# A change to a kernel

A Trainium2 kernel in raw Bass. Each change is traced through the code before it is run; then its result is given, and at the end why.

## The inputs

From the reference program:

~~~python
D_MODEL = 1024
BATCH = 1
SEQ = 256
DEPTH = 2
SSM_GROUP = 16
SSM_GROUPS = 32
SSM_WIDTH = SSM_GROUP * SSM_GROUPS
SSM_STATE = 64
N_HEADS = 8
HEAD_DIM = 64
V_DIM = 2 * HEAD_DIM
QK_WIDTH = N_HEADS * 2 * HEAD_DIM
ATTN_WIDTH = N_HEADS * V_DIM
Q_BLOCK = 128
ROPE_THETA = 10000.0
IN_COLS = SSM_WIDTH + 2 * QK_WIDTH + ATTN_WIDTH + 2 * D_MODEL
SPLITS = [SSM_WIDTH,
          SSM_WIDTH + QK_WIDTH,
          SSM_WIDTH + 2 * QK_WIDTH,
          SSM_WIDTH + 2 * QK_WIDTH + ATTN_WIDTH,
          SSM_WIDTH + 2 * QK_WIDTH + ATTN_WIDTH + D_MODEL]
D_FF = 2816
N_EXPERTS = 8
TOP_K = 2
N_DENSE = (DEPTH + 1) // 2
N_MOE = DEPTH // 2
EPS = 1e-6
SUBLN_EPS = 1e-5
kernel_name = 'hybrid_s5_diffattn_moe_trunk'
~~~

The reference program's inputs, by name, type and shape:

~~~text
x: float32 [1, 256, 1024]
positions: int32 [1, 256]
mix_norm: float32 [2, 1024]
w_in: float32 [2, 1024, 5632]
ssm_lambda_re: float32 [2, 32, 64]
ssm_lambda_im: float32 [2, 32, 64]
ssm_log_dt: float32 [2, 32]
ssm_b_re: float32 [2, 32, 64, 16]
ssm_b_im: float32 [2, 32, 64, 16]
ssm_c_re: float32 [2, 32, 16, 64]
ssm_c_im: float32 [2, 32, 16, 64]
ssm_d: float32 [2, 32, 16]
w_glu: float32 [2, 512, 512]
b_glu: float32 [2, 512]
lambda_q1: float32 [2, 64]
lambda_k1: float32 [2, 64]
lambda_q2: float32 [2, 64]
lambda_k2: float32 [2, 64]
subln: float32 [2, 128]
w_proj_ssm: float32 [2, 512, 1024]
w_proj_attn: float32 [2, 1024, 1024]
w_out: float32 [2, 1024, 1024]
ffn_norm: float32 [2, 1024]
dense_w_gate: float32 [1, 1024, 2816]
dense_w_up: float32 [1, 1024, 2816]
dense_w_down: float32 [1, 2816, 1024]
router_w: float32 [1, 1024, 8]
moe_w_gate: float32 [1, 8, 1024, 2816]
moe_w_up: float32 [1, 8, 1024, 2816]
moe_w_down: float32 [1, 8, 2816, 1024]
final_norm: float32 [1024]
~~~

## The kernel

This version passes the check below. Parts that the changes do not touch are left out, as marked.

~~~python
import math
from contextlib import ExitStack
import numpy as np
import concourse.bass as bass
from concourse import mybir
F32 = mybir.dt.float32
F32R = mybir.dt.float32r
BF16 = mybir.dt.bfloat16
I32 = mybir.dt.int32
U32 = mybir.dt.uint32
ALU = mybir.AluOpType
ACT = mybir.ActivationFunctionType
# ... lines 13 to 29 left out
EPS, SUB_EPS = 1e-6, 1e-5
DOUBLINGS = [1 << n for n in range(6)]
PROLOGUE = False
NEG = -1.0e30
MAX_ROUNDS = EXPERTS + 3
TWO_PI_HI, TWO_PI_MID = 6.28125, 0.0019350051879882812
TWO_PI_LO = 2 * math.pi - TWO_PI_HI - TWO_PI_MID
ROUND = 12582912.0
PI_IN = 3.1415925
SLOT = 2048
SEG = 33
NRAW, NW, AHEAD = 4, 3, 2
LEAD = 48
RAW_POS = [i % 4 if i < 24 else (i - 24) % 3 for i in range(SEG)]
RAW_USES = [RAW_POS.count(p) for p in range(NRAW)]
GROUP_BLOCK = 512
BLOCK_COUNT = 18
U_BLOCK, GLU, GA1, PS0, PA0, WO0 = 0, 10, 11, 12, 14, 16
PAIR_OF = [0, 1, 0, 1, 0, 1, 0, 0, 0, 3, 0, 3, 0, 3, 1, 0, 3, 1]
LATE_SLOTS = [(GLU, 0, 1), (GA1, 0, 2), (GA1, 1, 2), (PA0, 0, 2), (PS0, 0, 1), (PS0 + 1, 0, 1), (PA0, 1, 2),
              (PA0 + 1, 0, 2), (PA0 + 1, 1, 2), (WO0, 0, 2), (WO0 + 1, 0, 2), (WO0, 1, 2), (WO0 + 1, 1, 2)]
EVAC_BY_ACT = {0, 5, 6, 7, 8, 9, 10, 11}
# ... lines 52 to 57 stand in the diff
BU_AT = {7: 0, 9: 1, 11: 2, 13: 3}
STATES_AT = {s + 1: b for s, b in BU_AT.items()}
Y_AT = {s + 2: b for s, b in BU_AT.items()}
GELU_AT = {s + 3: b for s, b in BU_AT.items()}
Z_LANDED_AT = 19
SETUP_MID = {5: [("bT", 2), ("bT", 3)]}
SETUP_TAIL = {4: [("bT", 0), ("bT", 1)], 5: [("tT", 0)]}
FFN_SETUP = {4: ([("bT", 0), ("bT", 1)], [("bT", 2), ("bT", 3)]), 6: ([("tT", 0)], [])}
def block_column(b):
    return (b - PS0 if b < PA0 else b - PA0 if b < WO0 else b - WO0) * 512
def lam_init(l):
    return 0.8 - 0.6 * math.exp(-0.3 * l)
FFN_SLOTS = [("g", 0), ("u", 0)]
for _j in range(NJ - 1):
    FFN_SLOTS += [("g", _j + 1), ("u", _j + 1), ("d", _j)]
FFN_SLOTS += [("d", NJ - 1)]
FFN_AT = {what: i for i, what in enumerate(FFN_SLOTS)}
NB = 6
ROUND_SLOTS = [(w, 0, h) for w in "gu" for h in range(2)]
ROUND_SLOTS += [("g", 1, 0), ("g", 1, 1), ("u", 1, 0), ("u", 1, 1)]
for _j in range(2, NB - 1):
    ROUND_SLOTS += [("g", _j, 0), ("d", 2 * _j - 4, 0), ("g", _j, 1), ("d", 2 * _j - 3, 0), ("u", _j, 0), ("u", _j, 1)]
# ... lines 80 to 104 left out
def mixer_mid(l, s):
    todo = list(SETUP_MID.get(s, [])) if l == 0 else []
    if s in (6, 8, 10, 12):
        todo.append(("qkT", (s - 4) // 2))
    if 0 <= s - 15 < HEADS:
        todo.append(("scores", s - 15))
    if 0 <= s - 16 < HEADS:
        todo.append(("wT", s - 16))
    if s == 30:
        todo.append(("mT", 1))
    return todo
def mixer_tail(l, s):
    todo = list(SETUP_TAIL.get(s, [])) if l == 0 else []
    if 0 <= s - 16 < HEADS:
        todo.append(("o", s - 16))
    if 0 <= s - 17 < HEADS:
        todo.append(("oT", s - 17))
    if s in BU_AT:
        todo.append(("bu", BU_AT[s]))
    if s in Y_AT:
        todo.append(("y", Y_AT[s]))
# ... lines 126 to 134 stand in the diff
                TR.append((_l, _w, _h))
            if _w in ("qkT", "mT"):
                TR += [(_l, _w, 2 * _h), (_l, _w, 2 * _h + 1)]
    TR += [(_l, "h2", g) for g in range(4)]
    if _l == 0:
        TR += [(1, _w, _h) for _j in FFN_SETUP for _part in FFN_SETUP[_j] for _w, _h in _part]
    TR += [] if _l == 0 else [(1, "logitsT", 0), (1, "logits", 0), (1, "places", 0)]
TR_AT = {what: n for n, what in enumerate(TR)}
ROUND_TR = ["ST0", "ST1"] + [f"act{j}" for j in range(NB)]
def block_width(j):
    return 512 if j < NB - 1 else FF - 512 * (NB - 1)
def trunk(nc, t):
    ctx = ExitStack()
    with ctx:
        here = [(nc.sbuf_base + 63) // 64 * 64]
        def at(name, shape, dt, addr):
            return nc.alloc_sbuf_tensor_at(name, list(shape), dt, offset=addr)
        def size(shape, dt):
            n = 2 if dt == BF16 else 4
            for s in shape[1:]:
                n *= s
# ... lines 156 to 280 left out
        S = at("select", [P, NT, P], BF16, a_hT + 12288)
# ... lines 282 to 354 left out
        PS = ctx.enter_context(nc.psum_tensor("psum", [P, 8, 512], F32))
# ... lines 356 to 368 left out
        s_of, s_ss, s_rstd, s_xn = sem("out_times_gain"), sem("norm_sum"), sem("norm_rstd_ready"), sem("x_normed_ready")
        s_gr, s_xf, s_ft = sem("gain_row_landed"), sem("x_summed"), sem("dense_down_written")
        s_tr, s_thi = sem("tr_written"), sem("tr_hi_taken")
        s_trf = [sem("tr_free_even"), sem("tr_free_odd")]
# ... lines 373 to 394 left out
        TR0 = len(TR)
# ... lines 396 to 402 left out
        def used(seg, i, r=None):
# ... lines 404 to 407 left out
                if h == n - 1:
                    return s_acc, 2 * (BLOCK_COUNT * (seg // 2) + blk + 1)
                mine = sum(1 for k in range(i + 1) if slot_block(k)[1] != slot_block(k)[2] - 1)
                return s_used, (0 if seg == 0 else USED_MIX + USED_FFN) + mine
            if seg == 1:
                kind, j = FFN_SLOTS[i]
                if kind == "u":
                    return s_gu, j + 1
                if (kind, j) == ("d", NJ - 1):
                    return s_ft, 4
                return s_used, USED_MIX + sum(1 for k in range(i + 1) if FFN_SLOTS[k][0] != "u")
            if i in LAST_UP:
                return s_gu, r * NB + (GU0 + LAST_UP.index(i) + 1)
            mine = sum(1 for k in range(i + 1) if k not in LAST_UP)
            return s_used, r * USED_ROUND + (USED0 + mine)
        def nslot(seg, i, r=None):
            return seg * SEG + i if seg < 3 else r * SEG + (3 * SEG + i)
        def by_lag(a):
            return a[:, :, :, :].rearrange("p j c k -> p (c k) j")
        def by_block(a):
            return a[:, :, :].rearrange("p c (k j) -> p (c k) j", j=LAGS)
        def gate_bank(j):
# ... lines 430 to 436 stand in the diff
                return s_trf[n % 2], n // 2 + 1
            return s_trf[n % 2], r * (R_TR // 2) + (n // 2 + 1)
        def raw_of(seg, i):
            p = (RAW_POS if seg < 3 else ROUND_POS)[i]
            return raw[:, p, :] if p < NRAW else rawx[:, 0, :]
# ... lines 442 to 448 stand in the diff
                a = (p + 2) % NW * SLOT + (LEAD if stationary(seg, i) else 0)
                return wh[:, a:a + SLOT], wl[:, a:a + SLOT]
            return whx[p - NW][:, 0, :], wlx[p - NW][:, 0, :]
        def landed(seg, i, r=None):
            if seg < 3:
                p = RAW_POS[i]
                return s_raw[p], 16 * (seg * RAW_USES[p] + RAW_POS[:i + 1].count(p))
            p = ROUND_POS[i]
            n = (3 * RAW_USES[p] if p < NRAW else 0) + ROUND_POS[:i + 1].count(p)
            return s_raw[p], r * (16 * ROUND_USES[p]) + 16 * n
        def act_split(act, seg, i, r=None, ahead=False):
            s, val = landed(seg, i, r)
            act.wait_ge(s, val + 16 * ROUND_USES[ROUND_POS[i]] if ahead else val)
            if seg == 3 and (r is not PROLOGUE):
                back = before_in(ROUND_POS, i)
                if ahead:
                    s, val = used(3, back + SEG, r)
                elif back >= 0:
                    s, val = used(3, back, r)
                else:
                    s, val = used(3, back + SEG, r)
# ... lines 470 to 477 left out
        def dve_split(dve, seg, i, r=None, ahead=False):
# ... lines 479 to 504 left out
        def _(sp):
# ... lines 506 to 538 left out
            def shift_direct(l):
                sp.wait_ge(s_tmz, l + 1)
                sp.wait_ge(*freed(TR_AT[l, "tT", 0]))
# ... lines 542 to 545 left out
            for seg in range(3):
                for i in range(SEG):
# ... lines 548 to 553 left out
                    if (seg, i) == (1, 5):
                        sp.wait_ge(s_xn, 8)
# ... lines 556 to 612 left out
        def _(pool):
# ... lines 614 to 637 left out
            for l in range(DEPTH):
                if l == 1:
                    pool.wait_ge(s_xn, 8)
# ... lines 641 to 672 left out
        def _(act):
# ... lines 674 to 688 left out
            def norm_hi(l, which, groups=range(4)):
                for g in groups:
                    n = TR_AT[l, ("h1", "h2")[which], g]
                    q, kh = g // 2, g % 2
                    act.wait_ge(s_tr, n + 1)
                    nc.scalar.activation(hTh[:, 4 * kh:4 * kh + 4, q * P:(q + 1) * P],
                                         bank(norm_bank(l, which, g)).rearrange("p (k n) -> p k n", n=P), ACT.Copy).then_inc(s_thi, 1)
            def trig():
                act.wait_ge(s_q1, 1)
                nc.scalar.activation(s5m[:, :, :], q1[:, :, :], ACT.Exp).then_inc(s_trig, 1)
                act.wait_ge(s_ang, 1)
                NA = NT * 32
                own.do(nc.scalar.activation(sinT[:, :, :], angr[:, 0:NA].rearrange("p (t f) -> p t f", t=NT), ACT.Sin))
                nc.scalar.activation(s5s[:, :, :], angr[:, NA:].rearrange("p (l q) -> p l q", l=DEPTH), ACT.Sin).then_inc(s_trig, 1)
                own.do(nc.scalar.activation(cosT[:, :, :], angk[:, 0:NA].rearrange("p (t f) -> p t f", t=NT), ACT.Sin))
                nc.scalar.activation(s5c[:, :, :], angk[:, NA:].rearrange("p (l q) -> p l q", l=DEPTH), ACT.Sin).then_inc(s_trig, 1)
            def setup_taken(l, w, h):
                n = TR_AT[l, w, h]
                act.wait_ge(s_tr, n + 1)
                b = bank(4 + n % 2)
                if w == "bT":
                    i = nc.scalar.activation(Bt[:, h // 2, 8 * (h % 2):8 * (h % 2) + 8, :].rearrange("p q n -> p (q n)"), b, ACT.Copy)
                else:
                    i = nc.scalar.activation(TS[:, :, :].rearrange("p q n -> p (q n)"), b[:, 0:PAIRS * GCH], ACT.Copy)
                i.then_inc(s_trf[n % 2], 1)
            act_split(act, 0, 0)
# ... lines 715 to 721 stand in the diff
                    act.wait_ge(s_lams, 1)
# ... lines 723 to 729 stand in the diff
                            act.wait_ge(s_acc, 2 * B0 + q + 1)
                            nc.scalar.activation(uS[:, :, 2 * q:2 * q + 2, :].rearrange("p i c k -> p i (c k)"),
                                                 bank(q).rearrange("p (n i) -> p i n", i=LAGS), ACT.Copy).then_inc(s_accA, 1)
                    if s == 21:
                        for c in range(CT):
                            act.wait_ge(s_acc, 2 * (B0 + GLU) + c // 2 + 1)
                            i = nc.scalar.activation(glt[:, c, :], bank(2 * PAIR_OF[GLU] + c // 2)[:, (c % 2) * 256:(c % 2 + 1) * 256],
                                                     ACT.Tanh, scale=0.5, bias=bglu[:, l, c:c + 1])
                            if c % 2:
                                i.then_inc(s_accA, 1)
                    if s in (12, 14):
                        b = 5 + (s - 12) // 2
                        for q in range(NT):
                            act.wait_ge(s_acc, 2 * (B0 + b) + q + 1)
                            nc.scalar.activation(v[:, q, (b - 5) * 512:(b - 4) * 512],
                                                 bank(2 * PAIR_OF[b] + q), ACT.Copy).then_inc(s_accA, 1)
                    if s in (16, 18, 20, 23):
                        b = {16: 7, 18: 8, 20: 9, 23: GA1}[s]
                        dst, col = (gs, ga)[b >= 9], b in (8, GA1)
                        if s == 16:
                            act.wait_ge(s_rot, QUADS * (l + 1))
# ... lines 751 to 754 left out
                    if 0 <= s - 18 < HEADS:
# ... lines 756 to 760 left out
                        nc.scalar.activation(yBh[:, h, :], bank(4 + n % 2)[:, 0:256], ACT.Copy,
                                             scale=subg[:, l:l + 1]).then_inc(s_thi, 1)
                    if 0 <= s - 17 < HEADS:
                        act.wait_ge(*freed(TR_AT[l, "o", s - 17]))
# ... lines 765 to 810 left out
                    if s in (28, 30):
                        for g in (s - 28, s - 27):
                            n = TR_AT[l, "mT", g]
                            act.wait_ge(s_tr, n + 1)
                            nc.scalar.activation(hTh[:, 2 * g:2 * g + 2, :],
                                                 bank(4 + n % 2).rearrange("p (k n) -> p k n", k=2), ACT.Copy,
                                                 scale=0.5).then_inc(s_thi, 1)
# ... lines 818 to 821 left out
                norm_hi(l, 1, [0, 1])
                norm_sum(1, 1, (s_accV, ACCV_L * (l + 1)), outsq[1])
                norm_hi(l, 1, [2, 3])
                if l == 1:
                    act.wait_ge(s_ss, 16)
                    act.dma_start(gfin[:, :], t["final_norm"].rearrange("(o d) -> o d", o=1).to_broadcast([P, D])).then_inc(s_gf, 16)
                if l == 0:
                    split_ahead(act_split, act, seg, SEG - 1)
                    for j in range(NJ):
                        if j < NJ - 1:
                            split_ahead(act_split, act, 1, FFN_AT["g", j + 1] - AHEAD)
                            split_ahead(act_split, act, 1, FFN_AT["u", j + 1] - AHEAD)
                        act.wait_ge(*used(1, FFN_AT["g", j]))
                        if j:
                            act.wait_ge(s_act, j)
                        nc.scalar.activation(sg[:, :], bank(gate_bank(j)), ACT.Silu).then_inc(s_sg, 1)
                        for w, h in FFN_SETUP.get(j - 1, ([], []))[0]:
                            setup_taken(1, w, h)
                        split_ahead(act_split, act, 1, FFN_AT["d", j] - AHEAD)
                        act.wait_ge(s_act, j + 1)
                        nc.scalar.activation(aTh[:, j % 2], act_t[:, :].rearrange("p (k n) -> p k n", k=2),
                                             ACT.Copy).then_inc(s_thi, 1)
                        for w, h in FFN_SETUP.get(j - 1, ([], []))[1]:
                            setup_taken(1, w, h)
# ... lines 846 to 854 stand in the diff
                act_split(act, 3, i, PROLOGUE)
            def hs_hi(b, g):
                nc.scalar.activation(hsh[:, 4 * g:4 * g + 4, :], b.rearrange("p (k n) -> p k n", n=P), ACT.Copy).then_inc(s_hsh, 1)
            act.wait_ge(s_lg, 1)
            nc.scalar.activation(den[:, :], ex2[:, :], ACT.Exp).then_inc(s_lg, 1)
            act.wait_ge(*(s_xn, 16))
            for q in range(NT):
                nc.scalar.activation(xnh[:, q, :], xn[:, q, :], ACT.Copy).then_inc(s_xh, 1)
            for g in range(2):
                act.wait_ge(s_hsw, g + 1)
                hs_hi(bank(2 + g), g)
            act.wait_ge(s_route, 1)
            rounds = act.value_load(rI[0:1, 0:1], min_val=EXPERTS, max_val=MAX_ROUNDS)
            def act_round(r, first):
                def written(name):
                    n = TR0 + ROUND_TR.index(name)
                    act.wait_ge(s_tr, r * R_TR + (n + 1))
                    return bank(4 + n % 2)
                def act_hi(j):
                    b, n = written(f"act{j}"), block_width(j)
                    nc.scalar.activation(bTh[:, j % 2, 0:n // P, :], b[:, 0:n].rearrange("p (k n) -> p k n", n=P),
                                         ACT.Copy).then_inc(s_thi, 1)
                for i in range(SEG):
# ... lines 878 to 883 left out
                    if first and i in MID_AT:
                        q = MID_AT.index(i)
# ... lines 886 to 889 left out
                    if i in LAST_UP:
                        j = LAST_UP.index(i)
# ... lines 892 to 905 left out
        def _(dve):
            own = Own(dve, s_dve)
            V = nc.vector
            def times_gain(n, q, c, ready=None):
                cs = slice(c * 512, (c + 1) * 512)
                if (q, c) == (0, 0):
                    dve.wait_ge(s_gr, 16 * (n + 1))
                if ready:
                    dve.wait_ge(*ready)
                own.do(V.tensor_tensor(xn[:, q, cs], x[:, q, cs], grow[:, cs], ALU.mult))
            def row_scale(n, q):
                dve.wait_ge(s_rstd, NT * n + q + 1)
                own.settle()
                for c in range(2):
                    cs = slice(c * 512, (c + 1) * 512)
                    V.tensor_scalar(xn[:, q, cs], xn[:, q, cs], rstd[:, q:q + 1], None, ALU.mult).then_inc(s_xn, 1)
# ... lines 922 to 1052 left out
                cr, ci = (Craw[:, c].rearrange("p q (o n) -> p q o n", o=1).to_broadcast([P, PAIRS, LAGS, GCH]) for c in range(2))
                pr, pi = (lamC[:, c, :, ls].rearrange("p d (q o) -> p q d o", o=1).to_broadcast([P, PAIRS, LAGS, GCH])
                          for c in range(2))
                if part == 0:
                    own.do(V.tensor_tensor(x1, cr, pr, ALU.mult))
                    own.do(V.tensor_tensor(x2, ci, pi, ALU.mult))
                    own.settle()
                    own.do(V.tensor_tensor(Ere[:, :, 1:LAGS + 1, :], x1, x2, ALU.subtract))
                    own.settle()
                    return
                own.do(V.tensor_tensor(x1, cr, pi, ALU.mult))
                own.do(V.tensor_tensor(x2, ci, pr, ALU.mult))
                own.settle()
                own.do(V.tensor_tensor(x1, x1, x2, ALU.add))
                own.settle()
                V.tensor_scalar(Ein[:, :, 1:LAGS + 1, :], x1, -1.0, None, ALU.mult).then_inc(s_e, 1)
                dve.wait_ge(s_e, l + 1)
            thi = [0]
            def lo_of(dst, src, hi, scale, n, last=True):
                i = V.scalar_tensor_tensor(dst, src, scale, hi.bitcast(F32), ALU.mult, ALU.subtract)
                if last:
                    i.then_inc(s_trf[n % 2], 1)
# ... lines 1075 to 1081 stand in the diff
            def rope(l, b, q):
                blk = BLOCK_COUNT * l + b
                dve.wait_ge(s_acc, 2 * blk + q + 1)
                if b > 1 and q == 0:
                    dve.wait_ge(s_tr, TR_AT[l, "qkT", 2 * (b - 1) + 1] + 1)
                src = bank(2 * PAIR_OF[b] + q).rearrange("p (g h f) -> p g h f", g=8, h=2)
                A = ropeA if q == 0 else ropeC
                Av = A[:, :].rearrange("p (g h f) -> p g h f", g=8, h=2)
                Bv = ropeB[:, :].rearrange("p (g h f) -> p g h f", g=8, h=2)
                cs, sn, ns = cosT[:, q, :], sinT[:, q, :], nsinT[:, q, :]
                bc3 = lambda a: a.rearrange("p (g f) -> p g f", g=1).to_broadcast([P, 8, 32])
                own.do(V.tensor_tensor(Av[:, :, 0, :], src[:, :, 0, :], bc3(cs), ALU.mult))
                own.do(V.tensor_tensor(Av[:, :, 1, :], src[:, :, 1, :], bc3(cs), ALU.mult))
                own.do(V.tensor_tensor(Bv[:, :, 0, :], src[:, :, 1, :], bc3(ns), ALU.mult))
                V.tensor_tensor(Bv[:, :, 1, :], src[:, :, 0, :], bc3(sn), ALU.mult).then_inc(s_accV, 1)
                accv[0] += 1
                dve.wait_ge(s_accV, accv[0])
                own.settle()
                V.tensor_tensor(A[:, :], A[:, :], ropeB[:, :], ALU.add).then_inc(s_rope, 1)
                rp[0] += 1
                dve.wait_ge(s_rope, rp[0])
            accv, rp = [0], [0]
# ... lines 1104 to 1136 left out
                    dve.wait_ge(s_acc, acc_count(l, b, q))
                    src = bank(2 * pair + q)
                    if b < WO0:
                        g_ = gs if b < PA0 else ga
                        i = V.scalar_tensor_tensor(g_[:, q, cs], g_[:, q, cs], 1.0, src, ALU.add, ALU.mult)
                    else:
                        i = V.tensor_tensor(x[:, q, cs], x[:, q, cs], src, ALU.add)
                    i.then_inc(s_accV, 1)
                    accv[0] += 1
            def turns(ns):
                for n in ns:
                    double_turns(own, n)
            angles()
            dve.wait_ge(s_grow, 2)
            for q in range(NT):
                dve.wait_ge(s_rstd, q + 1)
                for c in range(2):
                    cs = slice(c * 512, (c + 1) * 512)
                    V.scalar_tensor_tensor(xn[:, q, cs], x[:, q, cs], rstd[:, q:q + 1], bank(6 + c),
                                           ALU.mult, ALU.mult).then_inc(s_xn, 1)
            dve_split(dve, 0, 0)
# ... lines 1158 to 1164 stand in the diff
                if l == 0:
                    lambdas()
                B0 = BLOCK_COUNT * l
                for s in range(SEG):
                    kt = GELU_AT.get(s)
                    yb = bank(7)[:, (kt % 2) * 256:(kt % 2 + 1) * 256] if kt is not None else None
                    if 0 <= s - 17 < HEADS:
                        h = s - 17
                        n = TR_AT[l, "o", h]
                        dve.wait_ge(s_tr, n + 1)
                        if h:
                            dve.wait_ge(s_tr, TR_AT[l, "oT", h - 1] + 1)
                        V.tensor_copy(osb[:, :], bank(4 + n % 2)[:, 0:256]).then_inc(s_trf[n % 2], 1)
                    if 0 <= s - 16 < HEADS:
                        h = s - 16
                        dve.wait_ge(s_ex, HEADS * l + h + 1)
                        own.do(V.reciprocal(rs[:, 0:2], sm[:, 1:4:2]))
                        own.do(V.scalar_tensor_tensor(oeps[:, 2 * (h % 2):2 * (h % 2) + 2], sm[:, 0:4:2], SUB_EPS, sm[:, 0:4:2],
                                                      ALU.mult, ALU.mult))
                        own.settle()
                        own.do(V.scalar_tensor_tensor(c2[:, :], rs[:, 0:2], nlam[:, l:l + 1], sm[:, 0:4:2], ALU.mult, ALU.mult))
# ... lines 1186 to 1194 left out
                    if 0 <= s - 18 < HEADS:
                        h = s - 18
                        n = TR_AT[l, "oT", h]
                        thi[0] += 1
                        dve.wait_ge(s_thi, thi[0])
# ... lines 1200 to 1251 left out
                    if s in (28, 30):
                        for g in (s - 28, s - 27):
                            n = TR_AT[l, "mT", g]
                            thi[0] += 1
                            dve.wait_ge(s_thi, thi[0])
# ... lines 1257 to 1275 left out
                for c in range(2):
                    times_gain(n, 0, c, summed(0, c))
                row_scale(n, 0)
                times_gain(n, 1, 0, summed(1, 0))
                for g in (0, 1):
                    norm_lo(l, 1, g)
                times_gain(n, 1, 1, summed(1, 1))
                row_scale(n, 1)
                for g in (2, 3):
                    norm_lo(l, 1, g)
                thi[0] += 4
                if l == 0:
                    split_ahead(dve_split, dve, seg, SEG - 1)
                    for j in range(NJ):
# ... lines 1290 to 1299 left out
                            b_powers(1, j - 1)
                        if j in (3, 4):
                            c_powers(1, j - 3)
                        if j == 4:
                            start_turns(own, 1)
                            own.settle()
                        if 4 <= j < 10:
                            turns(DOUBLINGS[j - 4:j - 3])
                        thi[0] += 1
                        dve.wait_ge(s_thi, thi[0])
                        V.tensor_tensor(aTl[:, j % 2].rearrange("p k n -> p (k n)"), act_t[:, :],
                                        aTh[:, j % 2].rearrange("p k n -> p (k n)").bitcast(F32),
                                        ALU.subtract).then_inc(s_alo, 1)
                    split_ahead(dve_split, dve, 1, SEG - 2)
                    def dense_sum(q, c):
                        dve.wait_ge(s_ft, 2 * q + c + 1)
                        i = V.tensor_tensor(x[:, q, c * 512:(c + 1) * 512], x[:, q, c * 512:(c + 1) * 512],
                                            bank(2 * q + c), ALU.add)
                        i.then_inc(s_xf, 1)
                        return s_xf, 2 * q + c + 1
                    for c in range(2):
                        times_gain(2, 0, c, dense_sum(0, c))
# ... lines 1322 to 1331 stand in the diff
            V.tensor_tensor(rwl[:, :, :], rw[:, :, :], rwh[:, :, :].bitcast(F32), ALU.subtract).then_inc(s_rwl, 1)
            dve_split(dve, 3, 0, PROLOGUE)
            def select(first=False):
                own.settle()
                if first:
                    for q in range(NT):
                        V.tensor_scalar(S0[:, q, :], iota128[:, :], pcol[:, q:q + 1], None, ALU.is_equal).then_inc(s_S0, 1)
                for q in range(NT):
                    i = V.tensor_scalar(S[:, q, :], iota128[:, :], pcol[:, q:q + 1], None, ALU.is_equal)
                    if q:
                        i.then_inc(s_S, 1)
                    else:
                        own.do(i)
            n = TR_AT[1, "logitsT", 0]
            dve.wait_ge(s_tr, n + 1)
            V.tensor_copy(lgT[0:EXPERTS, :], bank(4 + n % 2)[0:EXPERTS, 0:SEQ]).then_inc(s_trf[n % 2], 1)
            n = TR_AT[1, "logits", 0]
            dve.wait_ge(s_tr, n + 1)
            V.tensor_copy(lg[:, :, :], bank(4 + n % 2)[:, 0:16].rearrange("p (t e) -> p t e", t=NT)).then_inc(s_trf[n % 2], 1)
            dve.wait_ge(*freed(n))
            for q in range(NT):
                own.do(V.max(top[:, q, :], lg[:, q, :]))
# ... lines 1354 to 1384 left out
            dve.wait_ge(*freed(n))
# ... lines 1386 to 1449 left out
            THI0 = thi[0]
            def dve_round(r, first):
                own.r = r
                his = [0]
                def hi_taken(name):
                    his[0] += 1
                    assert [w for w in ROUND_TR if w[:2] != "ST"][his[0] - 1] == name
                    dve.wait_ge(s_thi, r * NB + (THI0 + his[0]))
                    return TR0 + ROUND_TR.index(name)
# ... lines 1459 to 1463 left out
                for i in range(SEG):
                    if i == 3:
                        scattered(r)
                        for q in range(NT):
                            n = TR0 + ROUND_TR.index(f"ST{q}")
# ... lines 1469 to 1476 left out
                    if first and i in REST_AT:
                        q = REST_AT.index(i)
# ... lines 1479 to 1481 left out
                    if first and i in LO_AT:
                        q = LO_AT.index(i)
# ... lines 1484 to 1493 left out
                    if i in LAST_UP[:5] or i == 28:
                        j = LAST_UP.index(i) if i in LAST_UP else 5
                        n = block_width(j)
                        dve.wait_ge(s_sg, r * NB + (GU0 + j + 1))
                        if j == 5:
                            dve.wait_ge(s_tr, r * R_TR + (TR0 + ROUND_TR.index("act4") + 1))
# ... lines 1500 to 1517 left out
        def _(pe):
            mm = nc.tensor.matmul
            def mm3(out, lh, ll, rh, rl, start, stop):
                mm(out, lh, rh, start=start, stop=False)
                mm(out, ll, rh, start=False, stop=False)
                return mm(out, lh, rl, start=False, stop=stop)
            def tr_bank(n):
                if n >= 2:
                    pe.wait_ge(*freed(n - 2))
                return bank(4 + n % 2)
            def tr_bank_r(r, name):
                n = TR0 + ROUND_TR.index(name)
                pe.wait_ge(*freed(n - 2, r))
                return bank(4 + n % 2)
            def transposes(dst, srcs):
                for k, s in enumerate(srcs):
                    i = nc.tensor.transpose(dst[:, k * P:(k + 1) * P], s, ident[:, :])
                i.then_inc(s_tr, 1)
            def idle_products(n, b=7):
                for _ in range(n):
                    mm(bank(b)[:, 0:P], identb[:, :], maskb[:, :], start=True, stop=True)
            def to_T(l, name, n, groups=range(4)):
# ... lines 1540 to 1546 stand in the diff
                pe.wait_ge(s_bl, 2 * l + (h // 2 + 1 if w == "bT" else 2))
                if w == "tT":
                    pe.wait_ge(s_e, l + 1)
                halves = [slice(64 * g, 64 * g + 64) for g in range(2)]
                if w == "bT":
                    for k in range(8):
                        for r in halves:
                            i = mm(b[r, k * STATE:(k + 1) * STATE],
                                   Bl[l][r, h // 2, 8 * (h % 2) + k, :, :].rearrange("p d n -> p (d n)"), ident[r, r],
                                   start=(k == 0), stop=(k == 7))
                else:
                    for p in range(PAIRS):
                        for c, E in enumerate((Ere, Ein)):
                            for r in halves:
                                mm(b[r, p * GCH:(p + 1) * GCH], Bl[l][r, c, p, :, :].rearrange("p d n -> p (d n)"), E[r, p, 0, :],
                                   start=(p == 0 and c == 0), stop=False)
                    for r in halves:
                        i = mm(b[r, 0:PAIRS * GCH], ident[r, r], Dd[r, :, :].rearrange("p q n -> p (q n)"), start=False, stop=True)
                i.then_inc(s_tr, 1)
            def between(l, todo):
                for what, h in todo:
                    if what == "scores":
                        if h == 0:
                            acc_free(l, 5)
                            pe.wait_ge(*freed(TR_AT[l, "qkT", 9]))
# ... lines 1572 to 1588 left out
                    elif what == "o":
                        b = tr_bank(TR_AT[l, "o", h])
                        pe.wait_ge(*freed(TR_AT[l, "wT", h]))
# ... lines 1592 to 1609 left out
                    elif what == "bu":
                        if h == 0:
                            pe.wait_ge(s_u4, 16 * 32 * (l + 1))
                            pe.wait_ge(*freed(TR_AT[l, "bT", 2]))
                            pe.wait_ge(*freed(TR_AT[l, "bT", 3]))
# ... lines 1615 to 1635 left out
                                r = slice(64 * g, 64 * g + 64)
                                o = bank(7)[r, y0 + k * BLK:y0 + (k + 1) * BLK]
                                mm(o, Tm[r, p, :, :].rearrange("p j n -> p (j n)"), U4[r, p, :], start=(k == 0), stop=False)
                                mm(o[:, 1:BLK], Ere[r, p, 1:LAGS + 1, :].rearrange("p d n -> p (d n)"), S[r, 0, 0:BLK - 1], start=False, stop=False)
                                i = mm(o[:, 1:BLK], Ein[r, p, 1:LAGS + 1, :].rearrange("p d n -> p (d n)"), S[r, 1, 0:BLK - 1], start=False, stop=(k == 3))
                        i.then_inc(s_yc, 1)
                    elif what == "mT":
                        pe.wait_ge(s_m, 2 * l + h + 1)
                        for g in (2 * h, 2 * h + 1):
                            transposes(tr_bank(TR_AT[l, "mT", g]),
                                       [gs[:, q, k * P:(k + 1) * P] for k in (2 * g, 2 * g + 1) for q in range(NT)])
            def acc_free(l, b, q=1):
                if b in EVAC_BY_ACT:
                    pe.wait_ge(s_accA, ACCA_L * l + 2 * sum(1 for k in range(b) if k in EVAC_BY_ACT) + q + 1)
                else:
                    pe.wait_ge(s_accV, ACCV_L * l + 2 * sum(1 for k in range(b) if k not in EVAC_BY_ACT) + q + 1)
            pe.wait_ge(s_one, 1)
            pe.wait_ge(s_gr, 16)
            for c in range(2):
                mm(bank(6 + c), onerow[0:1, :], grow[0:1, c * 512:(c + 1) * 512], start=True, stop=True).then_inc(s_grow, 1)
            pe.wait_ge(s_const, 1)
# ... lines 1657 to 1669 stand in the diff
                    before = [k for k in range(blk) if PAIR_OF[k] == pair]
                    if h == 0:
                        if before:
                            acc_free(l, before[-1], q=0)
                        if blk == PA0:
                            pe.wait_ge(s_ex, HEADS * (l + 1))
# ... lines 1676 to 1682 stand in the diff
                        pe.wait_ge(s_ygl, 2 * (l + 1))
                    if blk == PA0:
                        pe.wait_ge(*freed(TR_AT[l, "oT", 3 + 4 * h]))
                    if blk == WO0:
                        pe.wait_ge(*freed(TR_AT[l, "mT", 1]))
                    pe.wait_ge(s_lo, nslot(seg, s) + 1)
                    H, L = parts(seg, s, 4)
                    if blk in (U_BLOCK, GLU):
                        ah, al = (hTh, hTl) if blk == U_BLOCK else (ySh, ySl)
                        for c in range(CT):
                            if c == 2:
                                if h == 0 and before:
                                    acc_free(l, before[-1], q=1)
                                between(l, mixer_mid(l, s))
                            o = bank(2 * pair + c // 2)[:, (c % 2) * 256:(c % 2 + 1) * 256]
                            for kk in range(4):
                                k = 4 * h + kk
                                cs = slice(c * P, (c + 1) * P)
                                i = mm3(o, H[:, kk, cs], L[:, kk, cs], ah[:, k, :], al[:, k, :],
                                        start=(k == 0 and c % 2 == 0), stop=(kk == 3 and h == nh - 1 and c % 2 == 1))
                            if h == nh - 1 and c % 2:
                                i.then_inc(s_acc, 1)
                            elif h < nh - 1 and c == CT - 1:
                                i.then_inc(s_used, 1)
                    else:
                        ah, al = ((ySh, ySl) if blk in (PS0, PS0 + 1) else (yBh, yBl) if blk in (PA0, PA0 + 1)
# ... lines 1709 to 1720 stand in the diff
                            if h == nh - 1:
                                i.then_inc(s_acc, 1)
                            elif q == NT - 1:
                                i.then_inc(s_used, 1)
                    between(l, mixer_tail(l, s))
                pe.wait_ge(*freed(TR_AT[l, "mT", 3]))
                for q in range(NT):
                    for s in (SEG - 2, SEG - 1):
                        blk, h, _ = slot_block(s)
                        if (q, s) == (1, SEG - 1):
                            to_T(l, "h2", 2 * l + 1, [0, 1])
                        pe.wait_ge(s_lo, nslot(seg, s) + 1)
                        H, L = parts(seg, s, 4)
                        for kk in range(4):
                            k = 4 * h + kk
                            tk = slice(q * P, (q + 1) * P)
                            i = mm3(bank(2 * PAIR_OF[blk] + q), hTh[:, k, tk], hTl[:, k, tk], H[:, kk, :], L[:, kk, :],
                                    start=False, stop=(kk == 3))
                        i.then_inc(s_acc, 1)
                idle_products(48, b=1)
                to_T(l, "h2", 2 * l + 1, [2, 3])
                idle_products(16)
                if l:
                    pe.wait_ge(*freed(TR_AT[l, "h2", 3]))
                if l == 0:
                    def gate_up2(j):
                        for n, what in enumerate("gu"):
# ... lines 1748 to 1752 left out
                            for c in range(2):
                                cs = slice(c * P, (c + 1) * P)
                                for k in range(KD):
                                    if (j, n, c, k % 4) == (0, 0, 0, 0):
                                        pe.wait_ge(*freed(TR_AT[0, "h2", 2 + k // 4]))
# ... lines 1758 to 1790 left out
            pe.wait_ge(*freed(TR_AT[1, "logitsT", 0]))
# ... lines 1792 to 1796 left out
            idle_products(28)
# ... lines 1798 to 1803 left out
            def gather(g):
                parts3 = (xnh, xnm, xnl)
                for part in parts3:
                    for kk in range(4):
                        k = 4 * g + kk
                        for q in range(NT):
                            i = mm(bank(2 + g)[:, kk * P:(kk + 1) * P], part[:, q, k * P:(k + 1) * P], S[:, q, :],
                                   start=(part is xnh and kk == 0 and q == 0), stop=(part is xnl and kk == 3 and q == 1))
                i.then_inc(s_hsw, 1)
            idle_products(12)
            pe.wait_ge(s_S0, NT)
            for g in range(2):
                for kk in range(4):
                    k = 4 * g + kk
                    for q in range(NT):
                        i = mm(bank(2 + g)[:, kk * P:(kk + 1) * P], xn[:, q, k * P:(k + 1) * P], S0[:, q, :],
                               start=(kk == 0 and q == 0), stop=(kk == 3 and q == 1))
                i.then_inc(s_hsw, 1)
            idle_products(20)
# ... lines 1823 to 1831 left out
            with pe.Fori(0, rounds) as r:
# ... lines 1833 to 1855 left out
                def down(i):
# ... lines 1857 to 1861 left out
                    pe.wait_ge(*freed(TR0 + ROUND_TR.index(f"act{j}"), r))
                    H, L = parts(3, i, 2)
                    for c in range(2):
                        for k in range(2):
                            kk = 2 * (d % 2) + k
                            m = mm3(bank(c), bTh[:, j % 2, kk, :], bTl[:, j % 2, kk, :], H[:, k, c * 512:(c + 1) * 512],
# ... lines 1868 to 1891 left out
            idle_products(32, b=4)
# ... lines 1893 to 1904 left out
def mixer_slot(a, l, i):
    blk, h, _ = slot_block(i)
    if blk == U_BLOCK:
# ... lines 1908 to 1966 left out
~~~

## The check

Each version is built for the chip and then run in the instruction-level simulator with its race detector on. The run must end, and the outputs must be finite and agree with the reference within bounds. A version can fail by a data race, a semaphore race, a deadlock, NaN or inf, wrong values, a read of memory that it has not written, or a refusal by the build. The simulator fills memory that was never written with NaN and refuses most reads of bytes that still belong to an earlier tile. The race detector takes semaphore waits and drains, with what follows from them, as order. Queue order serves between TensorE's matmuls and transposes, except in the row-tile case below; on another engine it does not order a compute instruction's write after an earlier compute instruction's read, whatever the distance. It also counts as data races, when nothing orders them, two engines on one PSUM bank and 32-partition quadrant, reads included; two matmuls from different row tiles of one tiling mode into one bank and quadrant; and two Pool instructions in which different Q7 cores both read or both write the same 16 partitions, the cores being counted from each operand's start partition. A wait on an engine's compute instruction covers its earlier compute instructions. Most reads of SBUF or PSUM bytes last written under another tensor's name are refused, padding included.

## Change 1, to the kernel above

~~~diff
--- before.py
+++ after.py
@@ -52,6 +52,8 @@
 ACCA_L = 2 * len(EVAC_BY_ACT)
 ACCV_L = 2 * (BLOCK_COUNT - len(EVAC_BY_ACT))
 def slot_block(i):
+    if i < 4:
+        return ((1, 0, 2), (U_BLOCK, 0, 2), (U_BLOCK, 1, 2), (1, 1, 2))[i]
     if i < 20:
         return i // 2, i % 2, 2
     return LATE_SLOTS[i - 20]
@@ -126,9 +128,10 @@
     if s == 27:
         todo.append(("mT", 0))
     return todo
+H1_ORDER = (0, 2, 1, 3)
 TR = []
 for _l in range(DEPTH):
-    TR += [(_l, "h1", g) for g in range(4)]
+    TR += [(_l, "h1", g) for g in H1_ORDER]
     for _s in range(SEG):
         for _w, _h in mixer_mid(_l, _s) + mixer_tail(_l, _s):
             if _w in ("wT", "o", "oT", "bT", "tT"):
@@ -430,7 +433,7 @@
             return 6
         def norm_bank(l, which, g):
             if (l, which) == (0, 0):
-                return (4, 5, 2, 3)[g]
+                return (4, 6, 5, 7)[g]
             return 4 + TR_AT[l, ("h1", "h2")[which], g] % 2
         def freed(n, r=None):
             if r is None:
@@ -442,7 +445,7 @@
         def stationary(seg, i):
             if seg == 1:
                 return i % NW != 1 and FFN_SLOTS[i][0] != "d"
-            return seg != 3 and i == 0
+            return False
         def split_of(seg, i):
             p = i % NW if seg < 3 else ROUND_POS[i]
             if p < NW:
@@ -715,7 +718,7 @@
             for l in range(DEPTH):
                 seg = 2 * l
                 if l == 0:
-                    norm_hi(l, 0, (0, 2, 1, 3))
+                    norm_hi(l, 0, H1_ORDER)
                 act_split(act, seg, 1)
                 if l == 0:
                     trig()
@@ -723,7 +726,7 @@
                     nc.scalar.activation(lame[:, :, :], lams[:, :, :], ACT.Exp).then_inc(s_lame, 1)
                 B0 = BLOCK_COUNT * l
                 for s in range(SEG):
-                    if s == 2:
+                    if s == 3:
                         if l:
                             act.wait_ge(s_zt, 16 * 32)
                         for q in range(2):
@@ -846,9 +849,9 @@
                     split_ahead(act_split, act, 1, SEG - 2)
                     for q, c in ((0, 0), (0, 1), (1, 0)):
                         norm_sum(q, c, (s_xf, 2 * q + c + 1), outsq[q])
-                    norm_hi(1, 0, [0])
+                    norm_hi(1, 0, H1_ORDER[:1])
                     norm_sum(1, 1, (s_xf, 4), outsq[1])
-                    norm_hi(1, 0, [1, 2, 3])
+                    norm_hi(1, 0, H1_ORDER[1:])
             act.wait_ge(s_rw, 16)
             nc.scalar.activation(rwh[:, :, :], rw[:, :, :], ACT.Copy).then_inc(s_rwh, 1)
             for i in range(RAHEAD):
@@ -1075,7 +1078,7 @@
             def norm_lo(l, which, g):
                 n = TR_AT[l, ("h1", "h2")[which], g]
                 q, kh = g // 2, g % 2
-                dve.wait_ge(s_thi, thi[0] + ((0, 2, 1, 3).index(g) if (l, which) == (0, 0) else g) + 1)
+                dve.wait_ge(s_thi, thi[0] + (g if which else H1_ORDER.index(g)) + 1)
                 at_ = (slice(None), slice(4 * kh, 4 * kh + 4), slice(q * P, (q + 1) * P))
                 V.tensor_tensor(hTl[at_], bank(norm_bank(l, which, g)).rearrange("p (k n) -> p k n", n=P), hTh[at_].bitcast(F32),
                                 ALU.subtract).then_inc(s_trf[n % 2], 1)
@@ -1158,7 +1161,7 @@
             for l in range(DEPTH):
                 seg = 2 * l
                 if l == 0:
-                    for g in (0, 2, 1, 3):
+                    for g in H1_ORDER:
                         norm_lo(l, 0, g)
                     thi[0] += 4
                 dve_split(dve, seg, 1)
@@ -1322,10 +1325,11 @@
                     half = dense_sum(1, 0)
                     row_scale(2, 0)
                     times_gain(2, 1, 0, half)
-                    times_gain(2, 1, 1, dense_sum(1, 1))
-                    norm_lo(1, 0, 0)
+                    half = dense_sum(1, 1)
+                    norm_lo(1, 0, H1_ORDER[0])
+                    times_gain(2, 1, 1, half)
                     row_scale(2, 1)
-                    for g in (1, 2, 3):
+                    for g in H1_ORDER[1:]:
                         norm_lo(1, 0, g)
                     thi[0] += 4
             dve.wait_ge(s_rwh, 1)
@@ -1540,7 +1544,7 @@
                 for g in groups:
                     q, kh = g // 2, g % 2
                     b = tr_bank(TR_AT[l, name, g]) if n else bank(norm_bank(0, 0, g))
-                    pe.wait_ge(s_xn, 4 * n + g + 1)
+                    pe.wait_ge(s_xn, 4 * n + (g + 1 if n or g % 2 == 0 else 4))
                     transposes(b, [xn[:, q, k * P:(k + 1) * P] for k in range(4 * kh, 4 * kh + 4)])
             def setup(l, w, h):
                 b = tr_bank(TR_AT[l, w, h])
@@ -1657,13 +1661,11 @@
             for l in range(DEPTH):
                 seg = 2 * l
                 if l == 0:
-                    to_T(l, "h1", 0)
+                    to_T(l, "h1", 0, H1_ORDER)
                 else:
                     idle_products(4)
-                    to_T(l, "h1", 2, [0, 1])
+                    to_T(l, "h1", 2, H1_ORDER[:1])
                     idle_products(20)
-                    to_T(l, "h1", 2, [2, 3])
-                    idle_products(16)
                 for s in range(SEG - 2):
                     blk, h, nh = slot_block(s)
                     pair = PAIR_OF[blk]
@@ -1676,7 +1678,8 @@
                         if blk == 9:
                             pe.wait_ge(s_yv, QUADS * (l + 1))
                     if blk == U_BLOCK:
-                        pe.wait_ge(*freed(TR_AT[l, "h1", 2 + h]))
+                        for g in (h, 2 + h):
+                            pe.wait_ge(*freed(TR_AT[l, "h1", g]))
                     if blk == GLU:
                         pe.wait_ge(s_ygl, 2 * l + 1)
                     if blk == PS0:
@@ -1709,12 +1712,18 @@
                                   else (hTh, hTl))
                         for q in range(NT):
                             if q:
+                                if (l, s) == (1, 0):
+                                    to_T(l, "h1", 2, H1_ORDER[2:])
                                 if h == 0 and before:
                                     acc_free(l, before[-1], q=1)
                                 between(l, mixer_mid(l, s))
                             o = bank(2 * pair + q)
+                            if s == 0:
+                                pe.wait_ge(*freed(TR_AT[l, "h1", 2 * q]))
                             for kk in range(4):
                                 k = 4 * h + kk
+                                if (l, s, q, kk) == (1, 0, 0, 2):
+                                    to_T(l, "h1", 2, H1_ORDER[1:2])
                                 tk = slice(q * P, (q + 1) * P)
                                 i = mm3(o, ah[:, k, tk], al[:, k, tk], H[:, kk, :], L[:, kk, :],
                                         start=(k == 0), stop=(kk == 3 and h == nh - 1))
~~~

### Trace

1. Hunks in order.
- `slot_block`: slots 0 to 3 become block 1 h0, block 0 h0, block 0 h1, block 1 h1. This touches PSUM pairs 1 (banks 2, 3) and 0 (banks 0, 1), `s_used` and `s_acc`.
- `H1_ORDER = (0, 2, 1, 3)` sets the order of the h1 entries in `TR` for both layers (`s_tr`, `s_trf`).
- `norm_bank` for layer 0 h1 becomes banks 4, 6, 5, 7 for groups 0 to 3.
- `stationary` drops slot 0 of segments 0 and 2, which moves a split slot inside `wh`/`wl` by 48.
- ACT: `norm_hi` order; U evacuation from s==2 to s==3; layer 1 h1 order.
- DVE: `norm_lo` count; h1 order; `norm_lo(1, 0, 0)` is put before `times_gain(2, 1, 1)`.
- PE: `s_xn` thresholds; transposes of layer 1 split around slot 0; U waits for groups h and 2+h; new waits at `s == 0`.

2. Do the slot counts still agree? PE slot 0 has h=0 and runs `elif q == NT - 1: i.then_inc(s_used, 1)`, giving 1. Slot 1 (U, h=0) increments at c == CT-1, giving 2. Slot 2 ends block 0, s_acc 1 and 2. Slot 3 ends block 1, s_acc 3 and 4. `used` yields (s_used, 1), (s_used, 2), (s_acc, 2), (s_acc, 4) in that order. Block 0 still finishes before block 1, so `2 * (B0 + blk) + q + 1` holds for the evacuations of blocks 0 and 1. The number of non-final slots stays two among the first four, so later counts do not move. In layer 1 the same numbers are added to 36 and to the segment base.

3. Layer 0 transposes. PE order is 0, 2, 1, 3, with `TR` indices 0, 1, 2, 3. Banks are 4, 5, 6, 7. Could PE overwrite banks 6 and 7, which hold the gain broadcast that DVE reads as `bank(6 + c)`? The write of bank 6 (g=1) waits for s_xn 4, and so does bank 7 (g=3), so all four DVE reads are complete. Groups 0 and 2 wait for 1 and 3, which are their own halves (q0 c0, q1 c0), and write banks 4 and 5. Closed by `(g + 1 if n or g % 2 == 0 else 4)`.

4. Consumers of those four. ACT `norm_hi(l, 0, H1_ORDER)` waits s_tr 1, 2, 3, 4. DVE waits `thi[0] + H1_ORDER.index(g) + 1`, which is 1, 2, 3, 4 in the same order. `s_trf` even gets n=0 then n=2; odd gets n=1 then n=3. Next comes n=4 in bank 4: `tr_bank(4)` waits freed(2), even ≥ 2, which includes n=0, the last user of bank 4. n=5 waits odd ≥ 2, which includes n=1, the last user of bank 5. Banks 6 and 7 are next used by later slots (`bu` in bank 6, y in bank 7), after slot 2 has waited for groups 1 and 3. All users call `norm_bank`, so no printed line retains the old bank numbers.

5. Slot 0, layer 0: does each product read finished hT? It is block 1, h=0, so k is 0 to 3. With q=0 it reads group 0, after freed(TR h1 0). With q=1 it reads group 2, after `freed(TR_AT[l, "h1", 2 * q])`, which is n=1. Slot 1 (U, h=0) reads k 0 to 3 over all 256 columns, and waits for groups 0 and 2. Slot 2 waits for groups 1 and 3. Slot 3 has no h1 wait of its own and reads k 4 to 7, but PE has already passed slot 2's waits. The hi part is covered too, since DVE's lo op waited for ACT's `s_thi`.

6. ACT evacuation of U at s==3. Could PE or ACT get stuck? PE slot 3 needs the split of slot 3, which needs only used(0). PE slot 4 (block 2, pair 0) waits `acc_free(l, 0, q=0)`, s_accA 1. ACT's evacuation waits s_acc 1 and 2, which slot 2 gives before slot 4. A split of slot 5 on either side of it waits used(2) = s_acc 2, also given by slot 2. No cycle. While ACT reads banks 0 and 1, PE slot 3 writes banks 2 and 3. The first reader of U4 is `bu` at slot 7, behind `s_u4`, so the later start hurts only time.

7. Moved split slot. Slot i=0 has p=0, so a = 2·2048 = 4096, range 4096 to 6143. In segment 1, p=2 "g" slots carry LEAD: 2096 to 4143. So (2,0) now overlaps the tail of (1,29), 4096 to 4143, as well as (1,30) at 4144 to 6191. Does the wait cover both? The split of (2,0) takes the former p=0 user, (1,30) = u10, whose `used` is s_gu 11. It comes after g10 on PE, and a wait on an engine's compute instruction covers its earlier compute instructions. DVE's read of `wh` for slot 29 precedes its `s_lo`, which PE waited for. (1,32) is "d", without LEAD, 2048 to 4095, so it does not meet 4096. Toward segment 1, (1,2) at 2096 to 4143 overlaps (0,30)'s first columns; PE used slot 30 before slot 32, which is what (1,2) waits for. Reader and writers both address through the same function. The lines of `act_split` for segments below 3 are left out, yet its wait on the p=0 predecessor is untouched by the diff.

8. Layer 1 opening on PE: `to_T(..., H1_ORDER[:1])` waits s_xn 9, the first `row_scale(2, 0)` increment. Slot 0 then writes bank 2. Who read bank 2 last? `dense_sum(1, 0)`, before `row_scale(2, 0)`. Bank 3 was read by `dense_sum(1, 1)`. DVE now runs `half = dense_sum(1, 1)` and then `norm_lo(1, 0, 0)`, and PE waits freed(h1, 0) before the first product, so both banks are released. Banks 0 and 1 for slot 1 were released earlier still. Closed by `pe.wait_ge(*freed(TR_AT[l, "h1", 2 * q]))`.

9. Is there a cycle in layer 1?
- DVE `norm_lo(1,0,0)` needs ACT hi 0, which needs PE transpose 0, which needs s_xn 9. ACT's three norm_sums before it need s_xf up to 3. All given.
- ACT `norm_sum(1, 1)` needs s_xf 4, issued before `norm_lo`.
- `row_scale(2, 1)` needs rstd from that sum, without PE.
- PE at kk==2 transposes group 2 after s_xn 11, the q=1 c=0 half.
- At q=1 PE transposes group 1 (s_xn 10, freed of group 0), then group 3 (s_xn 12, freed of group 2). The latter needs ACT hi 2 and DVE lo 2, both next on their engines after transpose 2.
- PE then waits freed(group 2) and multiplies.

ACT and DVE both go 2, 1, 3, matching `TR`. Slot 0 needs only the split of (2,0), which precedes these sums as `split_ahead(..., 1, SEG - 2)`. No cycle.

10. Open accumulation. The transposes at kk==2 fall between products of bank 2's group. They write bank 4 or 5, and the Trainium skill says that `first_mm` clears bits of its own bank × quadrants only. Bank 2's bits stay. `idle_products(20)` writes bank 7, which the removed and earlier idle products used at this point also.

11. WAR on hTh/hTl in layer 1. ACT writes group 2, 1, 3 regions while PE slot 0 reads group 0: the slices are disjoint. The old FFN readers on PE precede the transpose for which ACT waits. `times_gain(2, 1, 1, half)` moved behind `norm_lo`; `row_scale(2, 1)` still does `own.settle()` after it. The gain row is still last read before s_xn 11.

12. `mixer_slot` and the DVE's slot for `rope(l, 1, q)` are in part left out. The printed head of `mixer_slot` calls `slot_block(i)`, and rope waits on s_acc 2·blk+q+1, whose completion slot (3) is the old one.

13. No fault is found. The riskiest new access is PE writing banks 2 and 3 in layer 1's slot 0, after the dense sums; it is closed by the freed(h1, 0) wait together with `half = dense_sum(1, 1)` standing before `norm_lo`. Second is the overwrite of gain banks 6 and 7, closed by the threshold 4. The forecast is that the version passes, with a small residue for the unseen lines.

Verdict before the run: it passes the check (chance of passing: 87 in 100).

### Result

The version passed the check. It also gave the right result on a Trainium2 chip.

## Why change 1 passed

A near version failed with a data race:

~~~text
PsumBankConflict: PSUM bank conflict (core 0): PE WRITE(psum) and the earlier Activation READ(psum) both use PSUM bank 2, partitions 0-31, and nothing orders them: the earlier instruction is Activation instruction #9 and engine PE is only synchronized with Activation instructions through #8.
Prior Instruction I-1539 : ACT Activation wait:S[tr_written]>=2 out=[dt.float32r@hT_hi_50_set+128:[[2048, 128], [256, 4], [1, 128]]] in=[dt.float32@psum_set+1024:[[4096, 128], [1, 512]], 0, 1, 0] func=ActivationFunctionType.Copy  update:S[tr_hi_taken]++1
[cut]
~~~

From that version to this one:

~~~diff
--- before.py
+++ after.py
@@ -434,5 +434,5 @@
         def norm_bank(l, which, g):
             if (l, which) == (0, 0):
-                return (4, 5, 2, 3)[g]
+                return (4, 6, 5, 7)[g]
             return 4 + TR_AT[l, ("h1", "h2")[which], g] % 2
         def freed(n, r=None):
@@ -1545,5 +1545,5 @@
                     q, kh = g // 2, g % 2
                     b = tr_bank(TR_AT[l, name, g]) if n else bank(norm_bank(0, 0, g))
-                    pe.wait_ge(s_xn, 4 * n + g + 1)
+                    pe.wait_ge(s_xn, 4 * n + (g + 1 if n or g % 2 == 0 else 4))
                     transposes(b, [xn[:, q, k * P:(k + 1) * P] for k in range(4 * kh, 4 * kh + 4)])
             def setup(l, w, h):
~~~

The change puts block 1, half 0 in slot 0. `PAIR_OF[1]` is 1, so PE's first products in layer 0 go to bank 2. The new wait before them, `freed(TR_AT[l, "h1", 2 * q])`, covers only group 0 at q=0.

In the near version `norm_bank` still gave `(4, 5, 2, 3)`, so group 2's transposes, second in `TR`, lay in bank 2. The message shows ACT's read of them: `S[tr_written]>=2`, input at `psum_set+1024` (2·512 elements, bank 2), output at `hT_hi` +128 (q=1). PE was synchronized only through #8, and this read is #9. The PE write is not named; it is likely slot 0's first product.

Before the change slot 0 was `U_BLOCK` on banks 0 and 1. Block 1 came at slot 2, after U's waits for groups 2 and 3.

Now `(4, 6, 5, 7)` keeps the layer 0 transposes out of banks 2 and 3. Banks 6 and 7 hold the gain broadcast that DVE reads as `bank(6 + c)`; the threshold 4 on `s_xn` for groups 1 and 3 covers all four reads. The near version did not need it, since it transposed into neither bank.

The deciding rule is the check's: two engines on one PSUM bank and quadrant, reads included, must be ordered. The Trainium skill's PSUM page describes the same collision as a hardware error.

The trace in hindsight. The forecast was right. Step 3 decided most: banks 4, 5, 6, 7 in order 0, 2, 1, 3, and `s_xn` 4 guarding the gain rows in 6 and 7. Step 5 checked slot 0 in layer 0 for finished hT data, but never asked which transposes had stood in banks 2 and 3, the hazard the near version shows. Step 13 ranked layer 1's writes of those banks first instead. Step 7 rested on left-out lines of `act_split`, step 12 on the rest of `mixer_slot`; the passing run settles both for the checker, and the chip run gave the right result.

To carry over. When a reordered slot makes matmuls write a PSUM bank earlier, list every engine still reading that bank's previous contents. Check that the wait before the first product covers each of those reads, not only the reads of the operands it needs.
